# A change to a kernel

A Trainium2 kernel in raw Bass. Each change is traced through the code before it is run; then its result is given, and at the end why.

## The inputs

From the reference program:

~~~python
D_MODEL = 1024
BATCH = 1
SEQ = 256
DEPTH = 2
GRID_W = 64
HEAD_DIM = 64
RMS_EPS = 1e-6
NEG_INF = -1e30
Q_BLOCK = 128
A_HEADS = 4
NA_ROWS_MAX = 8
NA_COLS = 16
B_HEADS = 4
DILATED_BRANCHES = ((128, 1), (512, 4), (2048, 16))
C_HEADS = 8
C_KV_HEADS = 2
ROPE_THETA = 10000.0
A_W = A_HEADS * HEAD_DIM
B_W = B_HEADS * HEAD_DIM
C_W = C_HEADS * HEAD_DIM
C_KV_W = C_KV_HEADS * HEAD_DIM
MIX_W = A_W + B_W + C_W
IN_SPLITS = (A_W, A_W, A_W, B_W, B_W, B_W, C_W, C_KV_W, C_KV_W)
IN_COLS = sum(IN_SPLITS)
N_GROUPS = 4
EXPERTS_PER_GROUP = 8
N_EXPERTS = N_GROUPS * EXPERTS_PER_GROUP
TOP_K_IN_GROUP = 2
D_EXPERT = 512
MOE_BLOCK = 256
kernel_name = "hybrid_na_dilated_gqa_hiermoe_encoder"
_drawn_inputs = setup_inputs
def setup_inputs(seed: int = 0) -> dict:
    key = jax.random.key(seed)
    ks = jax.random.split(key, 16)
    f32 = jnp.float32
    nrm = jax.random.normal
    return {
        "x": nrm(ks[0], (BATCH, SEQ, D_MODEL), f32),
        "norm1_g": 1.0 + 0.05 * nrm(ks[1], (DEPTH, D_MODEL), f32),
        "w_in": nrm(ks[2], (DEPTH, D_MODEL, IN_COLS), f32) * D_MODEL ** -0.5,
        "qk_norm_g": 1.0 + 0.05 * nrm(ks[3], (DEPTH, 3, 2, HEAD_DIM), f32),
        "na_rpb": 0.1 * nrm(ks[4], (DEPTH, A_HEADS, 2 * NA_ROWS_MAX - 1, 2 * NA_COLS - 1), f32),
        "mix_norm_g": 1.0 + 0.05 * nrm(ks[5], (DEPTH, MIX_W), f32),
        "w_out": nrm(ks[6], (DEPTH, MIX_W, D_MODEL), f32) * MIX_W ** -0.5,
        "norm2_g": 1.0 + 0.05 * nrm(ks[7], (DEPTH, D_MODEL), f32),
        "w_router_group": nrm(ks[8], (DEPTH, D_MODEL, N_GROUPS), f32) * D_MODEL ** -0.5,
        "b_router_group": 0.01 * nrm(ks[9], (DEPTH, N_GROUPS), f32),
        "w_router_expert": nrm(ks[10], (DEPTH, D_MODEL, N_EXPERTS), f32) * D_MODEL ** -0.5,
        "b_router_expert": 0.01 * nrm(ks[11], (DEPTH, N_EXPERTS), f32),
        "w_gate": nrm(ks[12], (DEPTH, N_EXPERTS, D_MODEL, D_EXPERT), f32) * D_MODEL ** -0.5,
        "w_up": nrm(ks[13], (DEPTH, N_EXPERTS, D_MODEL, D_EXPERT), f32) * D_MODEL ** -0.5,
        "w_down": nrm(ks[14], (DEPTH, N_EXPERTS, D_EXPERT, D_MODEL), f32) * D_EXPERT ** -0.5,
    }
def setup_inputs(seed=0):
    import zlib
    import numpy as np
    out = dict(_drawn_inputs(seed))
    spreads = {}
    factors = {'b_router_group': 5.938, 'b_router_expert': 3.823}
    for name, (base, spread) in spreads.items():
        noise = np.random.default_rng([zlib.crc32(name.encode()), seed]).standard_normal(out[name].shape)
        drawn = base * np.exp(spread * noise) if base else spread * noise
        out[name] = jnp.asarray(drawn.astype(out[name].dtype))
    for name, factor in factors.items():
        out[name] = (out[name] * factor).astype(out[name].dtype)
    return out
~~~

## The kernel

This version passes the check below. Parts that the changes do not touch are left out, as marked.

~~~python
from contextlib import ExitStack
import numpy as np
import concourse.bass as bass
from concourse import mybir
F32 = mybir.dt.float32
BF16 = mybir.dt.bfloat16
I32 = mybir.dt.int32
ALU = mybir.AluOpType
ACT = mybir.ActivationFunctionType
AX_X = mybir.AxisListType.X
P = 128
LAYERS = 2
SEQ, D = 256, 1024
TT = SEQ // P
KD = D // P
HD = 64
IN_COLS = 2304
EPS = 1e-6
BIG = 1e30
GRID = 64
SCALE = HD ** -0.5
GROUPS = ("C", "A", "B")
SEG0 = {"A": 0, "B": 768, "C": 1536}
SEG_COLS = 768
PARTS = {"C": ((512, 768), (0, 512)), "A": ((256, 768), (0, 256)), "B": ((256, 768), (0, 256))}
HEADS = {"C": (0, 8, 8, 2), "A": (10, 4, 14, 4), "B": (18, 4, 22, 4)}
NHEAD = 26
QUADS = [("C", 0, 0), ("C", 4, 0), ("C", 0, 1), ("C", 4, 1), ("A", 0, 0), ("A", 0, 1), ("B", 0, 0), ("B", 0, 1)]
NQ = len(QUADS)
CHUNKS = {"C": (0, 4, 4), "A": (4, 0, 2), "B": (6, 2, 2)}
OUTS = [(g, t, half) for g in GROUPS for t in range(2) for half in range(2)]
SUMS = [(g, t) for g in GROUPS for t in range(2)]
ROOTS = ("x0", "x1", "kC", "qC0", "qC1", "kA", "qA", "oC0", "kB", "qB", "oC1", "oA0", "oA1", "oB0", "oB1", "y0", "y1")
LENGTHS = ("kC", "qC0", "qC1", "kA", "qA", "kB", "qB")
TURNED = ("kC", "qC0", "qC1", "kA", "qA", "kB", "qB")
NG, NE, EPG = 4, 32, 8
DE = 512
KE = DE // P
PIECE = 2048
PIECES = 16
BESIDE = 7
AGAIN = 16
STATIC = (28, 29, 30, 31)
KINDS = [2, 2, 1, 1, 2] + [4] * 6
NS = len(STATIC)
NI = len(KINDS)
RANK0 = [sum(KINDS[:i]) for i in range(NI)]
TIME = [0, 1, 5, 2, 6, 3, 7, 4, 8, 9, 10]
PLACE = [P // n for n in KINDS]
ROUNDS = ("gate0", "gate1", "up0", "up1", "down0", "down1")
OUT_PIECES = (2, 3, 0, 1)
BESIDE_FREE = [("p_pv", 8, 24)] * 4 + [("p_logit", 2, 40), ("a_rows", TT, 41), ("p_pv", 8, 24)]
WHOLE_FROM = 3
TABLES, BIASES, TURNED_ROWS, ROWS, EARLY = PIECES + 2, PIECES + 3, PIECES + 4, PIECES + 5, PIECES + 6
BESIDE_LAST = 7
QUARTERED = {(l, *key): 9 * l + 3 * n - 2 for l in range(LAYERS) for key, n in (((1, 5, 1), 1), ((2, 0, 0), 2), ((2, 0, 1), 2), ((2, 0, 2), 3), ((2, 0, 3), 3))}
def whole(i, r):
    return i >= WHOLE_FROM and (i < NI - 1 or r < 2)
# ... lines 59 to 64 left out
        waits = {}
# ... lines 66 to 82 left out
        for i, it in enumerate(TIME):
# ... lines 84 to 97 left out
PLAN = ring_plan()
PROJ = TT * IN_COLS
PROBT = TT * 512
KEYS = 6 * SEQ
QUERIES = 6 * SEQ
WORK = PROJ + PROBT + KEYS + QUERIES
def encoder(nc, a, out):
    ctx = ExitStack()
    with ctx:
        def sb(name, shape, dt=F32):
            return ctx.enter_context(nc.sbuf_tensor(name, shape, dt))
        def sem(name):
            return ctx.enter_context(nc.semaphore(name))
# ... lines 111 to 146 left out
        firsts = sb("firsts", [P, 2, TT, 8])
        spare = sb("spare", [P, 1])
        again = sb("again", [1, AGAIN + 1], I32)
        again_start = sb("again_start", [P, AGAIN])
        dil = tables[:, 0:4 * 3 * P].rearrange("p (h s) -> p h s", h=4)
        rope = tables[:, 4 * 3 * P:PIECE].rearrange("p (t n d) -> p t n d", t=TT, n=4)
        rel = biased[:, 0:4 * 6 * GRID].rearrange("p (h r c) -> p h r c", h=4, r=6)
        qkg = biased[:, 4 * 6 * GRID:4 * 6 * GRID + 6 * HD].rearrange("p (n d) -> p n d", n=6)
        both = biased[:, 4 * 6 * GRID + 6 * HD:PIECE].rearrange("p (n d) -> p n d", n=2)
        proj = work[:, 0:PROJ].rearrange("p (t c) -> p t c", t=TT)
        probT = work[:, PROJ:PROJ + PROBT].rearrange("p (k s) -> p k s", k=TT)
        keys = work[:, PROJ + PROBT:PROJ + PROBT + KEYS].rearrange("p (j s) -> p j s", j=6)
        queries = work[:, PROJ + PROBT + KEYS:WORK].rearrange("p (j s) -> p j s", j=6)
        hT_flat = hT[:].rearrange("p k s -> p (k s)")
        queries_b = hT_flat[:, 0:2 * SEQ].rearrange("p (j s) -> p j s", j=2)
        mixed = h[:].rearrange("p (c s) -> p c s", c=KD)
        qk_b = h[:, D:2 * D].rearrange("p (t c) -> p t c", t=TT)
        x_kc = h[:].rearrange("p (t k c) -> p t k c", t=TT, k=KD)
        prob = [proj[:, :, c:c + 512].rearrange("p b (m s) -> p b m s", m=2) for c in (SEG0["C"], SEG0["B"])]
        turned_q = probT
        turned_k = keys[:, 2].rearrange("p (t c) -> p t c", t=TT)
        twice_k = keys[:, 4:6]
        k_c, q_a = proj[:, :, SEG0["C"] + 512:SEG0["C"] + 640], proj[:, :, 0:256]
        slots = [keys[:, 4], keys[:, 5], None, q_a[:, 0], q_a[:, 1], None, keys[:, 2], keys[:, 3]]
        def square_chunks(n):
            return k_c if slots[n] is None else slots[n].rearrange("p (c s) -> p c s", c=2)
        lengths = {"kC": h[:, 0:256].rearrange("p (t c) -> p t c", t=TT),
                   "qC0": h[:, 512:1024], "qC1": h[:, 0:512],
                   "kA": h[:, 1024:1536].rearrange("p (t c) -> p t c", t=TT),
                   "qA": h[:, 1536:2048].rearrange("p (t c) -> p t c", t=TT),
                   "kB": proj[:, :, 256:512], "qB": proj[:, :, 256:512]}
        staged = [queries.rearrange("p j s -> p (j s)"), hT_flat]
        heads_staged = [4, 2]
        gain_rows = [s[0:3 * KD, P + 250 * n:2 * P + 250 * n] for s, n in zip(staged, heads_staged)]
        STAGED = 2 * P + 2 * 250
        beside = [work[:, 0:PIECE], work[:, PIECE:2 * PIECE], tables, biased, hT_flat, x[:].rearrange("p t d -> p (t d)"), work[:, 2 * PIECE:3 * PIECE]]
        o = [2 * PIECE]
        def carve(n):
            o[0] += n
            return work[:, o[0] - n:o[0]]
        y = carve(D)
        hid = y[:, 0:DE]
        hidT = y[:, DE:2 * DE].rearrange("p (c s) -> p c s", c=KE)
        hot = carve(2 * TT * P).rearrange("p (n s) -> p n s", n=2 * TT)
        pickT = carve(TT * P).rearrange("p (t s) -> p t s", t=TT)
        pickw = carve(TT * P).rearrange("p (t s) -> p t s", t=TT)
        assert o[0] == 3 * PIECE
        pick = carve(TT * P).rearrange("p (t s) -> p t s", t=TT)
        xg = carve(KD * P).rearrange("p (k s) -> p k s", k=KD)
        lg, ra, rb = (carve(TT * 36).rearrange("p (t n) -> p t n", t=TT) for _ in range(3))
        oh = carve(2 * TT * NE).rearrange("p (c t n) -> p c t n", c=2, t=TT)
        oh1, oh2 = oh[:, 0], oh[:, 1]
        ohw = carve(2 * TT * NE).rearrange("p (c t n) -> p c t n", c=2, t=TT)
        chosen = carve(TT * NE // 2).bitcast(BF16).rearrange("p (t n) -> p t n", t=TT)
        beats = hot.rearrange("p n s -> p (n s)").rearrange("p (e f) -> p e f", f=NE)
        key, rank, base, cap, tmp1, tmp2, counts = (carve(NE) for _ in range(7))
        place, late = (carve(TT * NE).rearrange("p (t n) -> p t n", t=TT) for _ in range(2))
        seat = carve(2 * TT)
        seats = carve(NI * 2 * TT).rearrange("p (i n) -> p i n", i=NI)
        sorted_key = carve(NE)
        top = carve(TT * 8).rearrange("p (t n) -> p t n", t=TT)
        over_key, over_rest, over_top = carve(NE + NS), carve(NE + NS), carve(AGAIN)
        over_int = carve(4 * AGAIN).bitcast(I32).rearrange("p (n j) -> p n j", n=4)
        over_yes = carve(AGAIN)
        over_n = carve(1)
        assert o[0] <= WORK
        bank = [ctx.enter_context(nc.psum_tensor(f"bank{i}", [P, 512], F32)) for i in range(8)]
        d_x = [sem(f"d_x{t}") for t in range(TT)]
        d_ident, d_gains, d_rel, d_mask, d_rope, d_qkg, d_route, d_gain2, d_const, d_out = (
            sem("d_" + n) for n in ("ident", "gains", "rel", "mask", "rope", "qkg", "route", "gain2", "const", "out"))
        d_lower = [sem("d_lower0"), sem("d_lower1")]
        d_last, d_dil, p_part = [sem("d_last0"), sem("d_last1")], sem("d_dil"), sem("p_part")
        landed = [sem(f"landed{i}") for i in range(PIECES + BESIDE)]
        p_gains, p_xT, p_proj, p_flip, p_turn, p_s, p_pt, p_pv, p_sum, p_out, p_yT, p_logit, p_rank = (
            sem("p_" + n) for n in ("gains", "xT", "proj", "flip", "turn", "s", "pt", "pv", "sum", "out", "yT", "logit", "rank"))
        p_gather, p_round, p_pickT, p_hidT, p_down, p_back = (
            sem("p_" + n) for n in ("gather", "round", "pickT", "hidT", "down", "back"))
        frees = {"p_proj": p_proj, "p_out": p_out, "p_round": p_round, "p_down": p_down, "p_pv": p_pv, "p_logit": p_logit}
        g_fold = sem("g_fold")
        a_ms, a_sq, a_turn, a_exp, a_pt, a_mixed, a_yT = (
            sem("a_" + n) for n in ("ms", "sq", "turn", "exp", "pt", "mixed", "yT"))
        a_rows, a_again = sem("a_rows"), sem("a_again")
        frees["a_rows"] = a_rows
        a_rexp, a_silu, a_pickT, a_xg, a_hidT, a_y = (
            sem("a_" + n) for n in ("rexp", "silu", "pickT", "xg", "hidT", "y"))
        v_gains, v_xT, v_proj, v_rel, v_len, v_key, v_query, v_soft, v_norm, v_pt, v_sum, v_x, v_yT = (
            sem("v_" + n) for n in ("gains", "xT", "proj", "rel", "len", "key", "query", "soft", "norm", "pt", "sum", "x", "yT"))
        v_router, v_chosen, v_flags, v_order, v_step = (
            sem("v_" + n) for n in ("router", "chosen", "flags", "order", "step"))
        v_pick, v_pickw, v_xg, v_hid, v_y, v_istep = (sem("v_" + n) for n in ("pick", "pickw", "xg", "hid", "y", "istep"))
        v_back = [sem(f"v_back{n}") for n in range(4)]
        g_init, g_rstd, g_step, g_rope, g_route = (sem("g_" + n) for n in ("init", "rstd", "step", "rope", "route"))
        d_again = sem("d_again")
        r_pick, r_gather, r_xg, r_gate, r_up, r_silu, r_hid, r_hidT, r_hidT_out, r_pickT, r_pickT_out, r_down, r_y, r_back = (
            sem("r_" + n) for n in ("pick", "gather", "xg", "gate", "up", "silu", "hid", "hidT", "hidT_out", "pickT", "pickT_out",
                                    "down", "y", "back"))
        r_step, r_done = sem("r_step"), sem("r_done")
        seen = [sem(f"seen{i}") for i in range(5)]
        def group_in(l, g):
            pos = PLAN[l, "in", g][0]
            return ring[:, pos * PIECE:(pos + 3) * PIECE].rearrange("p (k c) -> p k c", k=KD)
        def rows(pos, k):
            piece = ring[:, pos * PIECE:(pos + 1) * PIECE] if pos < PIECES else beside[pos - PIECES]
            return piece.rearrange("p (k c) -> p k c", k=k)
        def rooted(l, name):
            return len(ROOTS) * l + ROOTS.index(name) + 1
        def need(eng, s, value):
            if value > 0:
                eng.wait_ge(s, value)
        def run_layers(eng, extra, mixers, first, item, rerun, seen_sem):
            eng.reg_mov(extra, 0)
            for l in range(LAYERS):
                mixers(l)
                first(l)
                for i in range(NI - 1):
                    item(l, i, l * NI + i)
                eng.wait_ge(v_flags, l + 1)
                eng.sem_inc(seen_sem, 1)
                count = eng.value_load(again[0:1, AGAIN:AGAIN + 1], min_val=0, max_val=AGAIN)
                with eng.If(count):
                    with eng.Fori(0, count) as j:
                        rerun(l, j, eng.snap(extra, min_val=0, max_val=64))
                        eng.reg_add(extra, extra, 1)
                eng.wait_ge(r_done, eng.snap(extra, min_val=0, max_val=64) + 1)
                eng.sem_inc(seen_sem, 1)
                item(l, NI - 1, l * NI + NI - 1)
        apart = nc.dram_tensor("apart", (P, STAGED), F32, kind="Internal").ap()
        d_apart = sem("d_apart")
        block = ctx.enter_context(nc.Block())
        BACK = [(0, 0), (1, 0), (0, 1), (1, 1)]
        SUM0 = 2
        LATE_BACK = 2
        def pair(i):
            return ((6, 7), (0, 1))[i % 2]
        def quad_queries(n):
            g, h0, _ = QUADS[n]
            return {"C": queries[:, h0 // 2:h0 // 2 + 2], "A": queries[:, 4:6], "B": queries_b}[g]
        def quad_keys(n, m):
            g, h0, _ = QUADS[n]
            return keys[:, {"C": h0 // 4, "A": 2 + m, "B": 4 + m}[g]]
        def quad_values(n, kt, head):
            g, h0, _ = QUADS[n]
            c = SEG0[g] + (640 + h0 // 4 * HD if g == "C" else 512 + head * HD)
            return proj[:, kt, c:c + HD]
        def quad_chunk(n):
            g, h0, _ = QUADS[n]
            return CHUNKS[g][0] + h0 // 2
        def quad_roots(n):
            g, h0, t = QUADS[n]
            return rsh[:, t, HEADS[g][0] + h0:HEADS[g][0] + h0 + 4]
        def unit(i):
            g = GROUPS[i // 4]
            return g, i % 2, PARTS[g][i % 4 // 2]
        def gain_source(l, n):
            name = ("norm1_g", "mix_norm_g", "norm2_g")[n]
            return a[name][l:l + 1].rearrange("l (k p) -> (l k) p", p=P)
        @block.sync
        def _(sp):
            extra = sp.alloc_register("sp_extra")
            xr = a["x"].rearrange("b (t p) d -> (b p) t d", t=TT)
            def spread(src):
                return src.partition_broadcast(P).rearrange("p a c -> p (a c)")
            def kept_no_more(l, pos):
                name, value = PLAN[l, "beside", pos]
                sp.wait_ge(frees[name], value)
            def dil_load(l):
                if l:
                    kept_no_more(l - 1, TABLES)
                sp.dma_start(dil, a["c_dil"]).then_inc(d_dil, 16)
            def staged_loads(l):
                kept_no_more(l - 1, TURNED_ROWS)
                sp.wait_ge(d_apart, 16 * APART_LOADS)
                sp.dma_start(hT_flat[:, 0:STAGED], apart).then_inc(d_rel, 16)
            def window_rows(l, h0, n):
                first = a["na_rpb"][l:l + 1, 0:1, 4:11, 0:GRID // 2 - 1]
                return bass.AP(first.tensor, first.offset + 15 - (GRID - 1) + 465 * h0, [[1, GRID], [465, n], [1, 250]])
            APART_LOADS = 8
            def staged_apart():
                for half in range(2):
                    lanes = slice(GRID * half, GRID * half + GRID)
                    sp.dma_start(apart[lanes, 0:P], a["c_flip"]).then_inc(d_apart, 16)
                    sp.dma_start(apart[lanes, P:P + 500].rearrange("p (h c) -> p h c", h=2), window_rows(1, 2 * half, 2)).then_inc(d_apart, 16)
                for n in range(3):
                    sp.dma_start(apart[n * KD:(n + 1) * KD, P + 500:STAGED], gain_source(1, n)).then_inc(d_apart, 16)
                sp.dma_start(apart[3 * KD:P, P + 500:STAGED], a["c_ident"][3 * KD:P]).then_inc(d_apart, 16)
            def bias_loads(l):
                sp.dma_start(staged[l][0:GRID, P:P + 1000].rearrange("p (h c) -> p h c", h=4), window_rows(l, 0, 4)).then_inc(d_rel, 16)
                sp.dma_start(staged[l][0:GRID, 0:P], a["c_flip"]).then_inc(d_rel, 16)
            def head_loads(l):
                if l:
                    kept_no_more(l - 1, TABLES)
                    kept_no_more(l - 1, BIASES)
                for half in range(2):
                    sp.dma_start(rope[:, :, 2 * half:2 * half + 2], a["c_rope"]).then_inc(d_rope, 16)
                sp.dma_start(qkg, a["qk_norm_g"][l:l + 1].rearrange("l m q d -> l (m q) d").partition_broadcast(P)
                             .rearrange("p l m d -> p (l m) d")).then_inc(d_qkg, 16)
            def route_loads(l):
                for w_name, b_name, lo, hi in (("w_router_group", "b_router_group", 0, NG),
                                               ("w_router_expert", "b_router_expert", NG, 36)):
                    sp.dma_start(w_route[:, :, lo:hi], a[w_name][l:l + 1].rearrange("l (k p) n -> (l p) k n", k=KD)).then_inc(d_route, 16)
                    sp.dma_start(b_route[:, lo:hi], spread(a[b_name][l:l + 1, :])).then_inc(d_route, 16)
            def weight(name, l, e):
                k = KE if name == "w_down" else KD
                w = a[name][l:l + 1, e].rearrange("l e (p k) c -> p (l e) k c", k=k)
                return w, k // 2
            def piece_in(l, i, r, e, expert):
                pos, _, waits = PLAN[l, i, r, e]
                for name, value in waits:
                    sp.wait_ge(frees[name], value)
                w, k = weight(("w_gate", "w_up", "w_down")[r // 2], l, expert)
                half = r % 2
                sp.dma_start(rows(pos, k), w[:, 0, half * k:half * k + k]).then_inc(landed[pos], 16)
            def quarter_in(l, i, r, e, expert, part):
                pos, _, waits = PLAN[l, i, r, e]
                assert [name for name, _ in waits] == ["p_round"]
                if part < 3:
                    sp.wait_ge(p_part, QUARTERED[l, i, r, e] + part)
                else:
                    for name, value in waits:
                        sp.wait_ge(frees[name], value)
                w, k = weight(("w_gate", "w_up", "w_down")[r // 2], l, expert)
                row, c0 = part * k // 4, part * 512 % (PIECE // k)
                sp.dma_start(rows(pos, k)[:, row:row + 1, c0:c0 + 512], w[:, 0, r % 2 * k + row:r % 2 * k + row + 1, c0:c0 + 512]).then_inc(landed[pos], 16)
            def whole_in(l, i, r, e, expert):
                pos, _, waits = PLAN[l, i, r, e]
                for name, value in waits:
                    sp.wait_ge(frees[name], value)
                w, k = weight(("w_gate", "w_up", "w_down")[r // 2], l, expert)
                two = (ring[:, pos * PIECE:(pos + 2) * PIECE] if pos < PIECES else work[:, 0:2 * PIECE] if pos == PIECES
                       else kept[:])
                sp.dma_start(two.rearrange("p (k c) -> p k c", k=2 * k), w[:, 0]).then_inc(landed[pos], 16)
            def lower_half_in(l, i, e, expert, part):
                pos, _, waits = PLAN[l, i, 5, e]
                if part == 0:
                    for name, value in waits:
                        sp.wait_ge(frees[name], value)
                w, k = weight("w_down", l, expert)
                ks, cols, done = [(slice(0, 2), slice(0, 512), landed[pos]), (slice(0, 1), slice(512, 1024), d_last[0]),
                                  (slice(1, 2), slice(512, 1024), d_last[1])][part]
                sp.dma_start(rows(pos, k)[:, ks, cols], w[:, 0, k + ks.start:k + ks.stop, cols]).then_inc(done, 16)
            def mixers(l):
                if l == 0:
                    sp.dma_start(ident[:], a["c_ident"]).then_inc(d_ident, 16)
                    sp.dma_start(x[:, 0], xr[:, 0]).then_inc(d_x[0], 16)
                for g in range(3):
                    if g == 1:
                        if l == 0:
                            bias_loads(l)
                        head_loads(l)
                        if l == 0:
                            sp.dma_start(colmask[:], a["c_colmask"]).then_inc(d_mask, 16)
                    if g == 2 and l == 0:
                        dil_load(l)
                        for name, dst in (("c_tri", tri), ("c_ones", ones)):
                            sp.dma_start(dst[:], a[name]).then_inc(d_const, 16)
                        sp.dma_start(rev[:], a["c_rev"][:, 0:NG]).then_inc(d_const, 16)
                        sp.dma_start(iota[:], a["c_iota"][:, 0:P]).then_inc(d_const, 16)
                        sp.dma_start(gain2[:], a["norm2_g"].rearrange("l (p k) -> p l k", k=KD)).then_inc(d_gain2, 16)
                        route_loads(l)
                    lo = SEG0[GROUPS[g]]
                    pos, _, waits = PLAN[l, "in", g]
                    for name, value in waits:
                        sp.wait_ge(frees[name], value)
                    if g == 0:
                        for n, (c0, c1) in enumerate(PARTS["C"]):
                            src = a["w_in"][l:l + 1, :, lo + c0:lo + c1].rearrange("l (k p) c -> (l p) k c", k=KD)
                            for half in range(2):
                                ks = slice(half * 4, half * 4 + 4)
                                sp.dma_start(group_in(l, g)[:, ks, c0:c1], src[:, ks]).then_inc(d_lower[n] if half else landed[pos + n], 16)
                                if l == n == half == 0:
                                    sp.dma_start(x[:, 1], xr[:, 1]).then_inc(d_x[1], 16)
                        continue
                    for half in range(2):
                        ks = slice(half * 4, half * 4 + 4)
                        src = a["w_in"][l:l + 1, :, lo:lo + SEG_COLS].rearrange("l (k p) c -> (l p) k c", k=KD)
                        sp.dma_start(group_in(l, g)[:, ks], src[:, ks]).then_inc(landed[pos + half], 16)
                for j in OUT_PIECES:
                    pos, _, waits = PLAN[l, "out", j]
                    for name, value in waits:
                        sp.wait_ge(frees[name], value)
                    src = a["w_out"][l:l + 1].rearrange("l (k p) c -> (l p) k c", k=KD)
                    sp.dma_start(rows(pos, 2), src[:, 2 * j:2 * j + 2]).then_inc(landed[pos], 16)
                if l:
                    dil_load(l)
                    route_loads(l)
                else:
                    staged_apart()
            def first(l):
                pass
            def named(l, r):
                return bass.ds(sp.value_load(order[0:1, r:r + 1], min_val=0, max_val=NE - 1), 1)
            def ordered(l, i):
                sp.wait_ge(v_order, 2 * l + 1 + (RANK0[TIME[i]] + KINDS[TIME[i]] > 16))
                sp.sem_inc(seen[0], 1)
            ahead = []
            def item(l, i, q):
                r0 = RANK0[TIME[i]]
                n = KINDS[TIME[i]]
                ids = [bass.ds(e, 1) for e in STATIC[r0:r0 + n]] if r0 < NS else []
                if i == 2:
                    ids = ahead[4 * l:4 * l + n]
                elif r0 >= NS:
                    ordered(l, i)
                if i == NI - 2 and l < LAYERS - 1:
                    staged_loads(l + 1)
                early = i == 1
                for r in range(6):
                    for e in range(n):
                        if i == r == e == 0:
                            continue
                        if early and PLAN[l, i, r, e][0] >= PIECES:
                            piece_in(l, 0, 0, 0, bass.ds(STATIC[0], 1))
# ... lines 459 to 501 left out
            def spread_to(scalar, src):
                s = scalar[:] if len(src.shape) == 2 else scalar[:].unsqueeze(1)
                return s.broadcast_to(list(src.shape))
            def root(dst, src, least):
                tt(src, src, spread_to(least, src), ALU.add).then_inc(g_step, 1)
                added[0] += 1
                g.wait_ge(g_step, added[0])
                tt(dst, src, spread_to(mhalf, src), ALU.pow).then_inc(g_rstd, 1)
            def row_root(l, which, c, value):
                g.wait_ge(a_ms, value)
                root(rstd[:, c:c + 1], ms[:, c:c + 1], eps)
            def head_root(l, name, t=None):
                q0, nq, k0, nk = HEADS[name[1]]
                lo, n = (k0, nk) if name[0] == "k" else (q0, nq)
                g.wait_ge(v_len, len(LENGTHS) * l + LENGTHS.index(name) + 1)
                if t is None:
                    root(rsh[:, :, lo:lo + n], msh[:, :, lo:lo + n], eps64)
                else:
                    root(rsh[:, t, lo:lo + n], msh[:, t, lo:lo + n], eps64)
            def sum_root(l, n):
                g.wait_ge(v_sum, len(SUMS) * l + n + 1)
                root(rstd[:, 4 + n:5 + n], ms[:, 4 + n:5 + n], eps)
            def rope_gains(l):
                g.wait_ge(d_rope, 32 * (l + 1))
                g.wait_ge(d_qkg, 16 * (l + 1))
                for n in (1, 0):
                    cos, gain = rope[:, :, 2 * n], qkg[:, 4 + n].unsqueeze(1).broadcast_to([P, TT, HD])
                    tt(cos, cos, gain, ALU.mult).then_inc(g_rope, 1)
                    sin = rope[:, :, 2 * n + 1].rearrange("p t (a b f) -> p t a b f", a=2, b=2)
                    other = qkg[:, 4 + n].rearrange("p (a b f) -> p a b f", a=2, b=2)
                    for b in range(2):
                        tt(sin[:, :, :, b], sin[:, :, :, b],
                           other[:, :, 1 - b].unsqueeze(1).broadcast_to([P, TT, 2, HD // 4]), ALU.mult).then_inc(g_rope, 1)
                two = qkg[:, 0:4].rearrange("p (m q) d -> p m q d", q=2)
                tt(both[:], two[:, :, 0], two[:, :, 1], ALU.mult).then_inc(g_rope, 1)
            def fold(l, n):
                g.wait_ge(a_mixed, NQ * l + n + 1)
                sq = square_chunks(n)
                tt(sq[:, 0], sq[:, 0], sq[:, 1], ALU.add).then_inc(g_fold, 1)
            g.wait_ge(g_init, 4)
            for l in range(LAYERS):
                row_root(l, "x", 0, 4 * l + 1)
                row_root(l, "x", 1, 4 * l + 2)
                head_root(l, "kC")
                rope_gains(l)
                head_root(l, "qC0", 0)
                head_root(l, "qC1", 1)
                head_root(l, "kA")
                fold(l, 0)
                head_root(l, "qA")
                fold(l, 1)
                sum_root(l, 0)
                g.wait_ge(d_route, 64 * (l + 1))
                g.wait_ge(v_gains, l + 1)
                tt(w_route[:], w_route[:], gains[:, 2 * KD:3 * KD].unsqueeze(2).broadcast_to([P, KD, 36]), ALU.mult).then_inc(g_route, 1)
                fold(l, 2)
                head_root(l, "kB")
                fold(l, 3)
                head_root(l, "qB")
                sum_root(l, 1)
                fold(l, 4)
                sum_root(l, 2)
                fold(l, 5)
                for n in range(3, 6):
                    sum_root(l, n)
                row_root(l, "y", 2, 4 * l + 3)
                row_root(l, "y", 3, 4 * l + 4)
        @block.tensor
        def _(pe):
            extra = pe.alloc_register("pe_extra")
            pe.wait_ge(d_ident, 16)
            transpose, matmul = nc.tensor.transpose, nc.tensor.matmul
            def warm(b, n):
                for _ in range(n):
                    matmul(bank[b][:, 0:3 * P].rearrange("p (n s) -> p n s", n=3), ident[:],
                           ident[:].unsqueeze(1).broadcast_to([P, 3, P]), start=True, stop=True)
            def turned(l, name):
                return len(TURNED) * l + TURNED.index(name) + 1
            def half_turned(l, t, j):
                if l == 0:
                    pe.wait_ge(d_x[t], 16)
                else:
                    pe.wait_ge(v_back[BACK.index((t, j))], l)
                for k in range(4):
                    last = transpose(bank[2 * t + j][:, k * P:k * P + P], x[:, t, (4 * j + k) * P:(4 * j + k + 1) * P], ident[:])
                last.then_inc(p_xT, 1)
            def x_turned(l, t, j):
                return 4 * l + (2 * t + j if l == 0 else 2 * j + t) + 1
            def project(l, i):
                name, t, (c0, c1) = unit(i)
                gi = i // 4
                pos, count, _ = PLAN[l, "in", gi]
                if i >= 2:
                    pe.wait_ge(v_proj, 12 * l + i - 1)
                    pe.wait_ge(a_sq, 12 * l + i - 1)
                for k in range(KD):
                    if i == 0 and k == 4:
                        if l == 0:
                            half_turned(l, 1, 0)
                        half_turned(l, 1, 1)
                    if i < 2 and k % 4 == 0:
                        pe.wait_ge(v_xT, x_turned(l, t, k // 4))
                    if gi == 0:
                        if i % 2 == 0 and k == 0:
                            pe.wait_ge(landed[pos + i // 2], 16 * count[i // 2])
                        elif i % 2 == 0 and k == 4:
                            pe.wait_ge(d_lower[i // 2], 16 * (l + 1))
                    elif i % 4 == 0 and k % 4 == 0:
                        pe.wait_ge(landed[pos + k // 4], 16 * count[k // 4])
                    last = matmul(bank[6 + i % 2][:, 0:c1 - c0], hT[:, k, t * P:t * P + P],
                                  group_in(l, gi)[:, k, c0:c1], start=(k == 0), stop=(k == KD - 1))
                last.then_inc(p_proj, 1)
            def gains_turned(l, b):
                if l == 0:
                    pe.wait_ge(d_gains, 48)
                else:
                    pe.wait_ge(d_rel, 48)
                transpose(bank[b][:, 0:3 * KD], gain_rows[l], ident[0:3 * KD, 0:3 * KD]).then_inc(p_gains, 1)
            def biases(l, hd, b):
                pe.wait_ge(d_rel, 32 + 16 * l)
                lo = GRID * (hd // heads_staged[l])
                lanes = slice(lo, lo + GRID)
                for half in range(2):
                    c = P + hd % heads_staged[l] * 250 + 31 * (1 - half)
                    at = staged[l][lanes, c:c + 1]
                    last = matmul(bank[b][64 * half:64 * half + 64, 0:6 * GRID], staged[l][lanes, 64 * half:64 * half + 64],
                                  bass.AP(at.tensor, at.offset, [list(at.ap[0]), [31, 6], [1, GRID]]), start=True, stop=True)
                last.then_inc(p_flip, 1)
            def turn_keys(l, gi):
                name = GROUPS[gi]
                pe.wait_ge(v_key, 3 * l + gi + 1)
                if gi:
                    pe.wait_ge(a_turn, turned(l, ("qC1", "qA")[gi - 1]))
                if gi == 2:
                    pe.wait_ge(v_sum, 6 * l + 1)
                for m in range(2):
                    for t in range(TT):
                        src = {"C": twice_k[:, t, m * P:m * P + P], "A": proj[:, t, 256 + m * P:256 + m * P + P],
                               "B": qk_b[:, t, 256 + m * P:256 + m * P + P]}[name]
                        last = transpose(bank[5][:, (2 * m + t) * P:(2 * m + t + 1) * P], src, ident[:])
                last.then_inc(p_turn, 1)
            def turn_queries_c(l, t):
                pe.wait_ge(v_query, 2 * l + t + 1)
                if t == 1:
                    pe.wait_ge(a_turn, turned(l, "kC"))
                for m in range(4):
                    c = SEG0["C"] + m * P
                    last = transpose(bank[4 + t][:, m * P:m * P + P], proj[:, t, c:c + P], ident[:])
                last.then_inc(p_turn, 1)
# ... lines 651 to 733 left out
            def routed_rows_turned(l, t):
                pe.wait_ge(v_x, 12 * l + 10 + 2 * t)
                for j in range(2):
                    for k in range(4):
                        last = transpose(bank[2 * t + j][:, k * P:k * P + P], x[:, t, (4 * j + k) * P:(4 * j + k + 1) * P], ident[:])
                    last.then_inc(p_yT, 1)
# ... lines 740 to 840 left out
            def gather_low(i, q):
                pe.wait_ge(v_pick, q + 1)
                if i >= 2:
                    pe.wait_ge(a_y, q - 1)
                gathers(p_gather, pair(i), 0, KD // 2)
            def gather_high(i, q):
                if i >= 2:
                    pe.wait_ge(v_y, q - 1)
                if i:
                    pe.wait_ge(a_pickT, q)
                gathers(p_gather, pair(i), KD // 2, KD)
            def gather(i, q):
                gather_low(i, q)
                gather_high(i, q)
            def first(l):
                pe.wait_ge(a_rows, TT * (l + 1))
                gather(0, l * NI)
# ... lines 858 to 893 left out
                def back(ns, of=i):
                    for n in ns:
                        t, half = BACK[n]
                        last = nc.tensor.matmul(bank[SUM0 + n][:, :], pickT[:, t, :], y[:, half * 512:half * 512 + 512],
                                                start=(of == 0), stop=(of == NI - 1))
                        last.then_inc(p_back, 1)
# ... lines 900 to 936 left out
                if i < NI - 2:
                    gather_low(i + 1, q + 1)
                pe.wait_ge(v_hid, q + 1)
                for c in range(KE):
                    last = nc.tensor.transpose(bank[b0][:, c * P:c * P + P], hidc[:, c, :], ident[:])
                last.then_inc(p_hidT, 1)
                if i < NI - 2:
                    gather_high(i + 1, q + 1)
                pe.wait_ge(a_hidT, q + 1)
                round_of(4, (b0, b1), hidT, p_round)
                if i < NI - 1:
                    round_of(5, (b0, b1), hidT, p_down)
                else:
                    lower_rows(0, (0, 1))
                if i < LATE_BACK:
                    return
                pe.wait_ge(a_pickT, q + 1)
                pe.wait_ge(a_y, q + 1)
                back((0, 1))
                if i == NI - 1:
                    lower_rows(1, (0, 1))
                    if l < LAYERS - 1:
                        for t in range(TT):
                            half_turned(l + 1, t, 0)
                pe.wait_ge(v_y, q + 1)
                back((2, 3))
            def rerun(l, j, x0):
                pe.wait_ge(r_pick, x0 + 1)
                gathers(r_gather, (0, 1))
                pe.wait_ge(r_xg, x0 + 1)
                pe.wait_ge(d_again, (x0 + 1) * 96)
                for b, done in ((6, r_gate), (7, r_up)):
                    for k in range(KD):
                        last = nc.tensor.matmul(bank[b][:, :], xg[:, k, :], rows(2 * b - 12 + k // 4, 4)[:, k % 4, :],
                                                start=(k == 0), stop=(k == KD - 1))
                    last.then_inc(done, 1)
                for t in range(TT):
                    last = nc.tensor.transpose(bank[0][:, t * P:t * P + P], pickw[:, t, :], ident[:])
                last.then_inc(r_pickT, 1)
                pe.wait_ge(r_hid, x0 + 1)
                for c in range(KE):
                    last = nc.tensor.transpose(bank[1][:, c * P:c * P + P], hidc[:, c, :], ident[:])
                last.then_inc(r_hidT, 1)
                pe.wait_ge(r_hidT_out, x0 + 1)
                for n in range(2):
                    for k in range(KE):
                        last = nc.tensor.matmul(bank[6 + n][:, :], hidT[:, k, :], rows(4 + k // 2, 2)[:, k % 2, n * 512:n * 512 + 512],
                                                start=(k == 0), stop=(k == KE - 1))
                last.then_inc(r_down, 1)
                pe.wait_ge(r_y, x0 + 1)
                pe.wait_ge(r_pickT_out, x0 + 1)
                for n, (t, half) in enumerate(BACK):
                    last = nc.tensor.matmul(bank[SUM0 + n][:, :], pickT[:, t, :], y[:, half * 512:half * 512 + 512],
                                            start=False, stop=False)
                last.then_inc(r_back, 1)
                pe.wait_ge(r_done, x0 + 2)
                pe.sem_inc(seen[1], 1)
            run_layers(pe, extra, mixers, first, item, rerun, seen[1])
        @block.scalar
        def _(act):
            extra = act.alloc_register("act_extra")
            activation, copy = nc.scalar.activation, nc.scalar.copy
            def turned(l, name):
                return len(TURNED) * l + TURNED.index(name) + 1
            def mean_squares(t, c):
                activation(h[:, t * D:t * D + D], x[:, t, :], ACT.Square, scale=D ** -0.5, accum_out=ms[:, c:c + 1]).then_inc(a_ms, 1)
            def x_squares(l, t):
                if l == 0:
                    act.wait_ge(d_x[t], 16)
                else:
                    for half in range(2):
                        act.wait_ge(v_back[BACK.index((t, half))], l)
                mean_squares(t, t)
            def head_squares(l, i):
                name, t, (c0, c1) = unit(i)
                which = ("k" if i % 4 < 2 else "q") + name
                if which == "qC":
                    dst, n = lengths["qC0" if t == 0 else "qC1"], 512
                else:
                    n = 128 if which == "kC" else 256
                    dst = lengths[which][:, t, :]
                act.wait_ge(v_proj, 12 * l + i + 1)
                if which == "qC" and t == 1:
                    act.wait_ge(v_len, len(LENGTHS) * l + 1)
                if which == "kB":
                    act.wait_ge(p_turn, turned(l, "qA"))
                if which == "qB":
                    act.wait_ge(v_len, len(LENGTHS) * l + LENGTHS.index("kB") + 1)
                activation(dst, bank[6 + i % 2][:, 0:n], ACT.Square, scale=rstd[:, t:t + 1]).then_inc(a_sq, 1)
            def keys_turned(l, gi):
                name = "k" + GROUPS[gi]
                act.wait_ge(p_turn, turned(l, name))
                copy(keys[:, 2 * gi:2 * gi + 2, :].rearrange("p k s -> p (k s)"), bank[5][:, :]).then_inc(a_turn, 1)
            def queries_c_turned(l, t):
                act.wait_ge(p_turn, turned(l, ("qC0", "qC1")[t]))
                copy(queries[:, 0:4, t * P:t * P + P], bank[4 + t][:, :].rearrange("p (k s) -> p k s", k=4)).then_inc(a_turn, 1)
            def queries_turned(l, gi):
                act.wait_ge(p_turn, turned(l, ("qA", "qB")[gi - 1]))
                dst = queries[:, 4:6, :] if gi == 1 else queries_b
                copy(dst.rearrange("p k s -> p (k s)"), bank[5][:, :]).then_inc(a_turn, 1)
            def exponentials(l, n):
                g, _, t = QUADS[n]
                act.wait_ge(v_soft, NQ * l + n + 1)
                if n == 0:
                    act.wait_ge(p_turn, turned(l, "qC1"))
                for b in range(2):
                    for m in range(2):
                        dst = prob[n % 2][:, b, m, :]
                        src = bank[2 * (n % 2) + b][:, m * SEQ:m * SEQ + SEQ] if g == "C" else dst
                        c = 2 * b + m
                        last = activation(dst, src, ACT.Exp, bias=nmax[:, n, c:c + 1],
                                          scale=quad_roots(n)[:, 2 * m + b:2 * m + b + 1] if g == "C" else 1.0,
                                          accum_out=den[:, n, c:c + 1])
                last.then_inc(a_exp, 1)
            def softmax_copied(l, n):
                act.wait_ge(p_pt, 2 * NQ * l + 2 * n + 1)
                if n:
                    act.wait_ge(p_pv, NQ * l + n)
                copy(probT[:, 0, :], bank[2 * (n % 2)][:, :]).then_inc(a_pt, 1)
            def heads_mixed(l, n):
                g, _, t = QUADS[n]
                chunk = quad_chunk(n)
                act.wait_ge(p_pv, NQ * l + n + 1)
                if n == 5:
                    act.wait_ge(p_sum, 6 * l + 2)
                for m in range(2):
                    gain = KD + (chunk + m + 4) % KD
                    nc.scalar.mul(mixed[:, chunk + m, t * P:t * P + P], bank[4][:, m * P:m * P + P], gains[:, gain:gain + 1])
                activation(square_chunks(n), bank[4][:, 0:256].rearrange("p (c s) -> p c s", c=2), ACT.Square,
                           scale=(CHUNKS[g][2] * P) ** -0.5).then_inc(a_mixed, 1)
            def routed_rows(l, t):
                act.wait_ge(v_x, 12 * l + 10 + 2 * t)
                mean_squares(t, 2 + t)
                act.wait_ge(p_yT, 4 * l + 2 * t + 2)
                copy(hT[:, 4:8, t * P:t * P + P], bank[2 * t + 1][:, :].rearrange("p (k s) -> p k s", k=4)).then_inc(a_yT, 1)
            def rows_copied(l, t):
                act.wait_ge(a_ms, 4 * l + 3 + t)
                copy(x_kc[:, t], x[:, t].rearrange("p (c k) -> p k c", k=KD)).then_inc(a_rows, 1)
            def rows_back(l):
                name, value = PLAN[l, "beside", ROWS]
                act.wait_ge(frees[name], value)
                for t in range(TT):
                    copy(x[:, t].rearrange("p (c k) -> p k c", k=KD), x_kc[:, t]).then_inc(a_again, 1)
            def first_loads():
                for n in range(3):
                    act.dma_start(gain_rows[0][n * KD:(n + 1) * KD], gain_source(0, n)).then_inc(d_gains, 16)
            def mixers(l):
                if l == 0:
                    first_loads()
                    act.wait_ge(g_init, 4)
                x_squares(l, 0)
                x_squares(l, 1)
                activation(spare[:], one[:], ACT.Exp)
                head_squares(l, 0)
                head_squares(l, 1)
                head_squares(l, 2)
                keys_turned(l, 0)
                head_squares(l, 3)
                queries_c_turned(l, 0)
                head_squares(l, 4)
                queries_c_turned(l, 1)
                exponentials(l, 0)
                exponentials(l, 1)
                head_squares(l, 5)
                softmax_copied(l, 0)
                head_squares(l, 6)
                heads_mixed(l, 0)
                softmax_copied(l, 1)
                exponentials(l, 2)
                head_squares(l, 7)
                heads_mixed(l, 1)
                exponentials(l, 3)
                keys_turned(l, 1)
                head_squares(l, 8)
                queries_turned(l, 1)
                softmax_copied(l, 2)
                head_squares(l, 9)
                heads_mixed(l, 2)
                softmax_copied(l, 3)
                heads_mixed(l, 3)
                exponentials(l, 4)
                head_squares(l, 10)
                keys_turned(l, 2)
                exponentials(l, 5)
                head_squares(l, 11)
                softmax_copied(l, 4)
                queries_turned(l, 2)
                heads_mixed(l, 4)
                softmax_copied(l, 5)
                exponentials(l, 6)
                heads_mixed(l, 5)
                exponentials(l, 7)
                softmax_copied(l, 6)
                heads_mixed(l, 6)
                softmax_copied(l, 7)
                heads_mixed(l, 7)
                routed_rows(l, 0)
                routed_rows(l, 1)
                rows_copied(l, 0)
                rows_copied(l, 1)
                act.wait_ge(v_router, l + 1)
                activation(ra[:, :, 32:36], ra[:, :, 32:36], ACT.Exp)
                activation(col[:, 4, :], col[:, 3, :], ACT.Exp).then_inc(a_rexp, 1)
            def gathered(i, q):
                act.wait_ge(p_gather, 2 * q + 2)
                for k in range(4, KD):
                    last = nc.scalar.mul(xg[:, k, :], bank[pair(i)[1]][:, (k - 4) * P:(k - 3) * P], gain2[:, q // NI, k:k + 1])
                last.then_inc(a_xg, 1)
            def first(l):
                gathered(0, l * NI)
# ... lines 1147 to 1163 left out
            def rerun(l, j, x0):
                act.wait_ge(r_gate, x0 + 1)
                nc.scalar.activation(hid, bank[6][:, :], ACT.Silu).then_inc(r_silu, 1)
# ... lines 1167 to 1173 left out
            def link(ins):
                steps[0] += 1
                ins.then_inc(v_step, 1)
                dve.wait_ge(v_step, steps[0])
            def seated(ins):
                places[0] += 1
                ins.then_inc(v_istep, 1)
                dve.wait_ge(v_istep, places[0])
            def wide(ap, n):
                return ap.unsqueeze(len(ap.shape)).broadcast_to(list(ap.shape) + [n])
            def over(ap, axis, n):
                shape = list(ap.shape)
                shape.insert(axis, n)
                return ap.unsqueeze(axis).broadcast_to(shape)
            def gains_turned(l, b):
                dve.wait_ge(p_gains, l + 1)
                nc.vector.tensor_copy(gains[:], bank[b][:, 0:3 * KD]).then_inc(v_gains, 1)
                dve.wait_ge(v_gains, l + 1)
            def rows_turned(l):
                for t, j in ((0, 0), (0, 1), (1, 0), (1, 1)) if l == 0 else BACK:
                    dve.wait_ge(p_xT, 4 * l + (2 * t + j if l == 0 else 2 * j + t) + 1)
                    tt(hT[:, 4 * j:4 * j + 4, t * P:t * P + P], bank[2 * t + j][:, :].rearrange("p (k s) -> p k s", k=4),
                       wide(gains[:, 4 * j:4 * j + 4], P), ALU.mult).then_inc(v_xT, 1)
# ... lines 1197 to 1209 left out
            def biases(l, hd, b):
                if l == hd == 0:
                    dve.wait_ge(d_mask, 16)
                dve.wait_ge(p_flip, 4 * l + hd + 1)
                tt(rel[:, hd], bank[b][:, 0:6 * GRID].rearrange("p (r c) -> p r c", c=GRID),
                   over(colmask[:], 1, 6), ALU.min).then_inc(v_rel, 1)
# ... lines 1216 to 1297 left out
            def softmax_copied(l, n):
                dve.wait_ge(p_pt, 2 * NQ * l + 2 * n + 2)
                if n:
                    dve.wait_ge(p_pv, NQ * l + n)
                nc.vector.tensor_copy(probT[:, 1, :], bank[2 * (n % 2) + 1][:, :]).then_inc(v_pt, 1)
            def sum_raised(l, n):
                dve.wait_ge(p_sum, 6 * l + n + 1)
                nc.vector.tensor_copy(ms[:, 4 + n:5 + n], bank[5][:, n:n + 1]).then_inc(v_sum, 1)
# ... lines 1306 to 1314 left out
            def routed_rows(l, t):
                dve.wait_ge(p_yT, 4 * l + 2 * t + 1)
                nc.vector.tensor_copy(hT[:, 0:4, t * P:t * P + P], bank[2 * t][:, :].rearrange("p (k s) -> p k s", k=4)).then_inc(v_yT, 1)
# ... lines 1318 to 1423 left out
            def placings(l):
                link(stt(rb[:, :, 0:NE], bank[5][:, 0:2 * NE].rearrange("p (t n) -> p t n", t=TT), 1.0, chosen[:],
                         ALU.add, ALU.mult))
                link(ts(rg[:, 0:TT, :], rb[:, :, 0:NE], -1.0, None, ALU.add))
# ... lines 1428 to 1447 left out
            def expert_order(l):
                dve.wait_ge(p_rank, 2 * l + 2)
                link(stt(key, bank[4][:, 2 * NE:3 * NE], 32.0, order_key[:], ALU.mult, ALU.add))
                ranked(key[0:1], 0)
                named(0)
            def expert_order_rest(l):
                link(nc.vector.match_replace(out=tmp1[0:1], in_to_replace=sorted_key[0:1, 8:16], in_values=tmp1[0:1], imm_value=-1.0))
                ranked(tmp1[0:1], 16)
                named(16)
                nc.vector.tensor_copy(counts, bank[4][:, 2 * NE:3 * NE])
            def ranked(rest, lo):
                link(nc.vector.max(sorted_key[0:1, lo:lo + 8], rest))
                link(nc.vector.match_replace(out=tmp1[0:1], in_to_replace=sorted_key[0:1, lo:lo + 8], in_values=rest, imm_value=-1.0))
                link(nc.vector.max(sorted_key[0:1, lo + 8:lo + 16], tmp1[0:1]))
            def named(lo):
                ts(order[:, lo:lo + 16], sorted_key[0:1, lo:lo + 16].bitcast(I32), NE - 1, None, ALU.bitwise_and).then_inc(v_order, 1)
# ... lines 1464 to 1502 left out
            def copy_gathered(i, q):
                dve.wait_ge(p_gather, 2 * q + 1)
                tt(xg[:, 0:4, :], bank[pair(i)[0]][:, :].rearrange("p (k s) -> p k s", k=4), wide(gain2[:, q // NI, 0:4], P), ALU.mult).then_inc(v_xg, 1)
# ... lines 1506 to 1532 left out
            def seats_marked(i, factors):
                for n in range(2 * TT):
                    last = ts(hot[:, n], iota[:, 0:P], seats[:, TIME[i], n:n + 1], factors[n], ALU.is_equal, ALU.mult)
                seated(last)
            def picks(i, q):
                seats_marked(i, [rstd[:, 2 + n % TT:3 + n % TT] for n in range(2 * TT)])
                tt(pick, hot[:, 0:TT], hot[:, TT:], ALU.add).then_inc(v_pick, 1)
                dve.wait_ge(v_pick, q + 1)
                seats_marked(i, [weights[:, n:n + 1] for n in range(2 * TT)])
                tt(pickw, hot[:, 0:TT], hot[:, TT:], ALU.add).then_inc(v_pickw, 1)
# ... lines 1543 to 1606 left out
_INS = ["x", "norm1_g", "w_in", "qk_norm_g", "na_rpb", "mix_norm_g", "w_out", "norm2_g", "w_router_group",
        "b_router_group", "w_router_expert", "b_router_expert", "w_gate", "w_up", "w_down"]
def shape_constants():
# ... lines 1610 to 1625 left out
    return {
        "c_rope": np.ascontiguousarray(rope, np.float32), "c_colmask": colmask.astype(np.float32),
        "c_flip": np.tile(np.eye(GRID, dtype=np.float32)[::-1], (1, 2)),
        "c_ident": np.eye(P, dtype=np.float32), "c_dil": dil.astype(np.float32),
        "c_tri": np.triu(np.ones((P, P)), 1), "c_ones": np.ones((P, P)),
        "c_iota": np.tile(np.arange(SEQ, dtype=np.float32), (P, 1)),
        "c_rev": np.tile(np.concatenate([np.arange(4, 0, -1), np.arange(32, 0, -1)]).astype(np.float32), (P, 1)),
    }
def kernel(**inputs):
# ... lines 1635 to 1643 left out
    for name, value in list({n: inputs[n] for n in _INS}.items()) + list(consts.items()):
        v = np.ascontiguousarray(value)
        arrays[f"in_{name}"] = v
        aps[name] = nc.dram_tensor(f"in_{name}", v.shape, _mybir.dt.from_np(v.dtype), kind="ExternalInput").ap()
    out = nc.dram_tensor("out", (1, SEQ, D), _mybir.dt.float32, kind="ExternalOutput").ap()
# ... lines 1649 to 1652 left out
~~~

## The check

Each version is built for the chip and then run in the instruction-level simulator with its race detector on. The run must end, and the outputs must be finite and agree with the reference within bounds. A version can fail by a data race, a semaphore race, a deadlock, NaN or inf, wrong values, a read of memory that it has not written, or a refusal by the build. The simulator fills memory that was never written with NaN and refuses most reads of bytes that still belong to an earlier tile.

## Change 1, to the kernel above

~~~diff
--- before.py
+++ after.py
@@ -212,6 +212,7 @@
         assert o[0] <= WORK
         bank = [ctx.enter_context(nc.psum_tensor(f"bank{i}", [P, 512], F32)) for i in range(8)]
         d_x = [sem(f"d_x{t}") for t in range(TT)]
+        d_right = sem("d_right")
         d_ident, d_gains, d_rel, d_mask, d_rope, d_qkg, d_route, d_gain2, d_const, d_out = (
             sem("d_" + n) for n in ("ident", "gains", "rel", "mask", "rope", "qkg", "route", "gain2", "const", "out"))
         d_lower = [sem("d_lower0"), sem("d_lower1")]
@@ -387,7 +388,8 @@
             def mixers(l):
                 if l == 0:
                     sp.dma_start(ident[:], a["c_ident"]).then_inc(d_ident, 16)
-                    sp.dma_start(x[:, 0], xr[:, 0]).then_inc(d_x[0], 16)
+                    for j in range(2):
+                        sp.dma_start(x[:, 0, j * 512:j * 512 + 512], xr[:, 0, j * 512:j * 512 + 512]).then_inc((d_x[0], d_right)[j], 16)
                 for g in range(3):
                     if g == 1:
                         if l == 0:
@@ -579,7 +581,7 @@
                 return len(TURNED) * l + TURNED.index(name) + 1
             def half_turned(l, t, j):
                 if l == 0:
-                    pe.wait_ge(d_x[t], 16)
+                    pe.wait_ge(d_right if (t, j) == (0, 1) else d_x[t], 16)
                 else:
                     pe.wait_ge(v_back[BACK.index((t, j))], l)
                 for k in range(4):
@@ -1003,6 +1005,8 @@
             def x_squares(l, t):
                 if l == 0:
                     act.wait_ge(d_x[t], 16)
+                    if t == 0:
+                        act.wait_ge(d_right, 16)
                 else:
                     for half in range(2):
                         act.wait_ge(v_back[BACK.index((t, half))], l)
~~~

### Trace

1. The hunks.
   - Hunk 1 allocates one semaphore, `d_right`.
   - Hunk 2 splits the SP load of `x[:, 0]` into columns 0:512 (incrementing `d_x[0]`) and 512:1024 (incrementing `d_right`).
   - Hunk 3 makes the PE's `half_turned(0, 0, 1)` wait on `d_right`; every other layer 0 half keeps `d_x[t]`.
   - Hunk 4 adds a `d_right` wait to ACT's `x_squares(0, 0)`.

2. Does the extra semaphore fit? The printed allocations before the change are:
   - `d_x` 2, the named `d_` group 10, `d_lower` 2, `d_last`/`d_dil`/`p_part` 4, `landed` 23: 41.
   - `p_` 13 and 6, `g_fold` 1: 61.
   - `a_` 7, 2 and 6: 76.
   - `v_` 13, 5, 6 and 4: 104.
   - `g_` 5, `d_again` 1, `r_` 14 and 2, `seen` 5, `d_apart` 1: 132.

   The new total is 133. The Trainium skill's overview gives 256 per NeuronCore, of which some are reserved, so one more likely fits. No SBUF or PSUM is added.

3. Are the DMA operands legal and equal in shape? `xr` is `(b p) t d`, that is [128, 2, 1024]. `xr[:, 0, 0:512]` is [128, 512], and so is `x[:, 0, 0:512]`; for j=1 both cover 512:1024. Together they cover exactly the old 1024 columns with no overlap. Both are fp32 with a contiguous last dimension and partitions in dim 0. The tuple index picks `d_x[0]` for j=0 and `d_right` for j=1.

4. Could one DMA's partial increments satisfy the other's wait? The skill's page on DMA bandwidth and descriptors warns that two DMAs in flight on one semaphore can meet a count early. Here each half owns its semaphore, and `x[:, 1]` owns `d_x[1]`. Each goes 0 to 16 once, and every printed wait asks for the full 16. No ordering between the two halves on the queue is assumed, so the right half landing first is harmless.

5. PE reads, layer 0.
   - (t,j)=(0,0): waits `d_x[0]`, reads `(4*0+k)*P` for k=0..3, columns 0 to 511. That is exactly the first DMA.
   - (0,1): waits `d_right`, reads columns 512 to 1023. That is exactly the second DMA.
   - (1,0) and (1,1): wait `d_x[1]`, whose load is unchanged.
   - Layer 1 takes the `else` branch with `v_back`, so `d_right` plays no part.

   The conditional is evaluated in Python. The column split coincides with the transpose split, so no transpose straddles it.

6. ACT reads. `mean_squares(0, 0)` reads `x[:, t, :]`, all 1024 columns. Its waits are `d_x[0]` at 16 and the new `d_right` at 16, both before the activation on the same engine. For t=1 only `d_x[1]` is needed, and it is present. Without hunk 4 the right half would be unordered; the added line closes it.

7. Does some other engine read or write `x[:, 0]` having relied on `d_x[0]` for all of it? GpSimd's `row_root` reads `ms` after `a_ms`, not `x`. DVE's `rows_turned` reads banks; in layer 0 it waits `p_xT` at 1, 2, 3, 4. Value 2 comes from the last transpose of (0,1) if the unseen caller keeps that order, and that transpose sits behind the `d_right` wait. DVE's residual addition is in left-out lines (`added`). It lies after the projections, which need all of `hT`, hence `v_xT` and `p_xT` for both halves. So an addition downstream inherits both landings even if its own direct wait names only `d_x[0]`.

8. Later rewriting of `x`: the expert piece in `beside[5]` is gated by `a_rows`, incremented after ACT has read `x`; ACT itself waited `d_right` much earlier. That write is therefore behind both initial loads.

9. Deadlock? SP issues both halves at the start of `mixers(0)`, with no wait before them, right after `c_ident`. The PE and ACT waits have unconditional increments. `if l == n == half == 0` still issues `x[:, 1]` afterwards.

10. PSUM: (0,0) fills bank 0 and (0,1) bank 1, so DVE may copy bank 0 while the PE is in bank 1. `p_xT` is on each half's last transpose, as before. An earlier start for the left half opens no new bank sharing. The calling lines in the PE's `mixers` are left out, but the wait is inside `half_turned` itself, so their order does not decide coverage of `x`.

11. Weighing: nothing failed. The riskiest new access is ACT's whole-row square over the split load, closed by `act.wait_ge(d_right, 16)`. Next is the PE's right half, closed by the `(0, 1)` condition. The forecast is a pass; the remaining doubt lies in unseen lines that touch `x[:, 0]`.

Verdict before the run: it passes the check (chance of passing: 95 in 100).

### Result

The version passed the check. It also gave the right result on a Trainium2 chip.

## Why change 1 passed

A near version failed with a semaphore race:

~~~text
SemaphoreRace: PE (I-2092) waits for semaphore $100 d_x0 >= 16, which can be met by SP (I-54) (incremented it to 16) and also by SP (I-55) (incremented it to 32): on hardware the wait may pass after either.
~~~

From that version to this one:

~~~diff
--- before.py
+++ after.py
@@ -213,4 +213,5 @@
         bank = [ctx.enter_context(nc.psum_tensor(f"bank{i}", [P, 512], F32)) for i in range(8)]
         d_x = [sem(f"d_x{t}") for t in range(TT)]
+        d_right = sem("d_right")
         d_ident, d_gains, d_rel, d_mask, d_rope, d_qkg, d_route, d_gain2, d_const, d_out = (
             sem("d_" + n) for n in ("ident", "gains", "rel", "mask", "rope", "qkg", "route", "gain2", "const", "out"))
@@ -389,5 +390,5 @@
                     sp.dma_start(ident[:], a["c_ident"]).then_inc(d_ident, 16)
                     for j in range(2):
-                        sp.dma_start(x[:, 0, j * 512:j * 512 + 512], xr[:, 0, j * 512:j * 512 + 512]).then_inc(d_x[0], 16)
+                        sp.dma_start(x[:, 0, j * 512:j * 512 + 512], xr[:, 0, j * 512:j * 512 + 512]).then_inc((d_x[0], d_right)[j], 16)
                 for g in range(3):
                     if g == 1:
@@ -581,5 +582,5 @@
             def half_turned(l, t, j):
                 if l == 0:
-                    pe.wait_ge(d_x[t], 16 * (j + 1) if t == 0 else 16)
+                    pe.wait_ge(d_right if (t, j) == (0, 1) else d_x[t], 16)
                 else:
                     pe.wait_ge(v_back[BACK.index((t, j))], l)
@@ -1004,5 +1005,7 @@
             def x_squares(l, t):
                 if l == 0:
-                    act.wait_ge(d_x[t], 32 if t == 0 else 16)
+                    act.wait_ge(d_x[t], 16)
+                    if t == 0:
+                        act.wait_ge(d_right, 16)
                 else:
                     for half in range(2):
~~~

The riskiest place is the first transpose group. `x[:, 0]` now arrives as two DMAs from one queue, and the PE starts on columns 0 to 511 before the rest is needed. The near version let both halves increment `d_x[0]` and had the PE wait for 16, then 32. The message names that wait: PE (I-2092) on `d_x0 >= 16` can be met by SP (I-54) or SP (I-55).

The DMA page of the Trainium skill gives the hardware rule. Up to 16 engines each add 1 as their share lands, and nothing orders two DMAs across those engines. Two in flight on one semaphore can therefore reach 16 with the left half incomplete. The near version's wait for 32 on ACT was sound, since only both full counts reach it.

Here `.then_inc((d_x[0], d_right)[j], 16)` gives each half its own count. `d_right if (t, j) == (0, 1) else d_x[t]` matches each group of four transposes to the half it reads. ACT squares the whole row, so it needs `act.wait_ge(d_right, 16)` beside `d_x[t]`. In the kernel before the change a single DMA made all 16 increments, so 16 meant the whole row.

The trace in hindsight. The forecast was right. Step 4 decided it: it named the shared-semaphore hazard that the near version ran into, and saw each half own a count. Steps 5 and 6 then matched the columns read to the waits. The 133 semaphores of step 2 recount correctly. Step 7 rested on left-out lines for DVE's residual addition and on unseen calling order in the PE's `mixers`; the pass settles both for the simulator, and the chip run gave the right result.

To carry over. When one load is split so that a reader can start on its first part, check that a part waited for on its own shares its semaphore with no other part in flight, and that every reader of the whole is ordered behind all parts. An intermediate count on a semaphore shared by DMAs in flight does not say which part landed.
